# A change to a kernel

A Trainium2 kernel in raw Bass for eight cores. Each change is traced through the code before it is run; then its result is given, and at the end why.

## The inputs

From the reference program:

~~~python
D_MODEL = 1024
BATCH = 1
SEQ = 1024
DEPTH = 2
DEC_BATCH = 8
DEC_SEQ = 4
PAST_LEN = 4096
PAGE_SIZE = 128
D_CONV_A = D_MODEL // 2
D_CONV_B = D_MODEL // 2
CONV_A_WIDTH = 31
CONV_B_WIDTH = 3
N_HEADS = 8
Q_LORA = 384
KV_LORA = 256
QK_NOPE = 128
QK_ROPE = 64
V_DIM = 128
ROPE_THETA = 10000.0
SM_SCALE = (QK_NOPE + QK_ROPE) ** -0.5
Q_BLOCK = 128
D_FF = -(-8 * D_MODEL // (3 * 256)) * 256
N_CONV_LAYERS = (DEPTH + 1) // 2
N_MLA_LAYERS = DEPTH // 2
RMS_EPS = 1e-6
LN_EPS = 1e-5
kernel_name = "hybrid_conformer_shortconv_mla_decoder_step"
~~~

The reference program's inputs, by name, type and shape, before any split over the cores:

~~~text
x_prompt: float32 [1, 1024, 1024]
x_sample: float32 [8, 4, 1024]
state_conv_a: float32 [1, 8, 30, 512]
state_conv_b: float32 [1, 8, 2, 512]
cache_kv_latent: float32 [1, 320, 128, 256]
cache_k_rope: float32 [1, 320, 128, 64]
page_table: int32 [8, 32]
mix_pre_gain: float32 [2, 1024]
mix_post_gain: float32 [2, 1024]
ffn_pre_gain: float32 [2, 1024]
ffn_post_gain: float32 [2, 1024]
w_ffn_gate: float32 [2, 1024, 2816]
w_ffn_up: float32 [2, 1024, 2816]
w_ffn_down: float32 [2, 2816, 1024]
w_in_conv: float32 [1, 1024, 2560]
conv_a_w: float32 [1, 31, 512]
conv_a_b: float32 [1, 512]
ln_a_gain: float32 [1, 512]
ln_a_bias: float32 [1, 512]
conv_b_w: float32 [1, 3, 512]
w_out_conv: float32 [1, 1024, 1024]
w_in_mla: float32 [1, 1024, 704]
q_norm_gain: float32 [1, 384]
w_uq: float32 [1, 384, 1536]
kv_norm_gain: float32 [1, 256]
w_uk: float32 [1, 256, 8, 128]
w_uv: float32 [1, 256, 8, 128]
w_o_mla: float32 [1, 1024, 1024]
~~~

## The kernel

This version passes the check below. Parts that the changes do not touch are left out, as marked.

~~~python
from contextlib import ExitStack
import numpy as np
import concourse.bass as bass
from concourse import mybir
F32 = mybir.dt.float32
F32R = mybir.dt.float32r
I32 = mybir.dt.int32
U32 = mybir.dt.uint32
ALU = mybir.AluOpType
ACT = mybir.ActivationFunctionType
AX_X = mybir.AxisListType.X
CORES = 8
# ... lines 13 to 22 left out
PAIR, GW = 340, 348
ALL_GROUPS = [slice(0, PAIR), slice(PAIR, 2 * PAIR), slice(2 * PAIR, TOKENS)]
D = 1024
DC = D // P
# ... lines 27 to 42 left out
ROW_MIX_PRE, ROW_MIX_POST, ROW_FFN_PRE, ROW_FFN_POST = 0, 16, 32, 48
# ... lines 44 to 51 left out
def split_product(pe, out, w_hi, w_lo, x_hi, x_lo, chunks, part=None):
# ... lines 53 to 59 left out
        self.groups = groups
        self.widths = [s.stop - s.start for s in groups]
        self.gw, self.tokens = max(self.widths), groups[-1].stop
class Norm:
# ... lines 64 to 66 left out
        sem = lambda n: nc.alloc_semaphore(f"{n}_{tag}")
        half = max((unit[3] + 1) // 2 for unit in units) * c.gw
        squares, self.rstd = space or [ctx.enter_context(nc.sbuf_tensor(f"norm_{n}_{tag}", [P, size], F32))[:]
                                       for n, size in (("squares", 2 * half), ("rstd", c.gw))]
        self.squares = [squares[:, j * half:(j + 1) * half].rearrange("p (k n) -> p k n", n=c.gw) for j in range(2)]
        self.total = total or ctx.enter_context(nc.psum_tensor(f"total_{tag}", [P, c.gw], F32))
        self.ready = ready or (lambda eng, g: None)
# ... lines 74 to 77 left out
    def count(self, u, kind):
        kinds = ("pre", "late") if kind in ("pre", "late") else (kind,)
        return sum(unit[1] in kinds for unit in self.units[:u + 1])
# ... lines 81 to 97 left out
    def wait_unit(self, eng, u):
        kind = self.units[u][1]
        if kind == "plain":
            eng.wait_ge(self.scaled, u + 1)
        else:
            for part in (self.residual_pool, self.residual_dve) if kind == "post" else (self.lo_pool, self.lo_dve):
                eng.wait_ge(part, self.count(u, kind))
# ... lines 105 to 119 left out
        (first, rest), chunks = self.squares, self.units[u][3]
# ... lines 121 to 153 left out
    def scale(self, dve, u, between=lambda: None):
# ... lines 155 to 181 left out
    def share(self, eng, u, part):
# ... lines 183 to 189 left out
        elif kind in ("pre", "late"):
            if kind == "late" and col is not None:
                if part:
                    for i, done in enumerate((self.lo_pool, self.lo_dve)):
                        eng.wait_ge(self.hi_set, 2 * self.count(u, kind) - 1 + i)
                        for k in range(*self.shares(u)[i]):
                            ins = eng.scalar_tensor_tensor(out=c.lo[:, k, at], in0=dst[:, k, at], scalar=c.param[:, col + k:col + k + 1],
# ... lines 197 to 218 left out
class Stream:
    def __init__(self, nc, c, tag, views, slots, first=0, gains=lambda n: None, whole=lambda n: True, released=None):
        self.c, self.views, self.slots, self.first, self.gains, self.whole = c, views, slots, first, gains, whole
        self.released = released or (lambda n: (self.lo_set, self.whole_count(n)))
        sem = lambda n: nc.alloc_semaphore(f"weights_{n}_{tag}")
        self.landed = [sem(f"landed{r}") for r in range(len(c.raw))]
        self.hi_set, self.lo_set, self.folded = sem("hi"), sem("lo"), sem("folded")
# ... lines 226 to 229 left out
    def landed_count(self, n):
        return 16 * sum(len(self.copies(i)) for i in range(n, self.first - 1, -len(self.landed)))
# ... lines 232 to 243 left out
        eng.wait_ge(self.folded, sum(self.gains(i) is not None for i in range(self.first, n + 1)))
# ... lines 245 to 252 left out
    def low(self, pool, n):
        s, r = self.slots(n), n % len(self.landed)
        pool.wait_ge(self.hi_set, self.whole_count(n))
        pool.tensor_tensor(self.c.w_lo[s][:], self.c.raw[r][:], self.c.w_hi[s][:].bitcast(F32), ALU.subtract).then_inc(self.lo_set, 1)
# ... lines 257 to 259 left out
    def product(self, pe, out, n, c, g, part=None):
# ... lines 261 to 270 left out
RAW = 3
# ... lines 272 to 283 left out
LOAD_RING, LOAD_LEAD, SPREADS = 4, 1, 2
TILES = QT + 1
def front_stage(nc, c, t):
    mix = c.acc
    with ExitStack() as ctx:
        sb = lambda n, s, d=F32: ctx.enter_context(nc.sbuf_tensor(n, s, d))
        sem = lambda n: nc.alloc_semaphore(n)
        ps = lambda n, s: ctx.enter_context(nc.psum_tensor(n, s, F32))
# ... lines 292 to 300 left out
        mean, rstd = flat[:, rest:rest + GW], [flat[:, rest + (1 + g) * GW:rest + (2 + g) * GW] for g in range(GROUPS)]
# ... lines 302 to 305 left out
        done, taken = sem("projected"), sem("products_taken")
# ... lines 307 to 309 left out
        early_hi, silu_done = sem("first_mix_hi"), sem("ln_silu_done")
# ... lines 311 to 317 left out
        stream = Stream(nc, c, "conv", conv_and_out_views(t), lambda n: n % RAW if n < CONV_BLOCKS else OUT_SLOT[n - CONV_BLOCKS])
# ... lines 319 to 331 left out
        landed = [sem(f"rows{i}_landed") for i in range(LOAD_RING)]
# ... lines 333 to 338 left out
        normed, operand_hi, operand_lo = sem("rows_normed"), sem("normed_hi_set"), sem("normed_lo_set")
# ... lines 340 to 492 left out
        def _(act):
# ... lines 494 to 529 left out
            def silu(g):
                act.wait_ge(scaled, g + 1)
                for k in range(CC):
                    act.activation(mix[:, k, c.groups[g]], mix[:, k, c.groups[g]], ACT.Silu, bias=c.param[:, ROW_LN_B + k:ROW_LN_B + k + 1],
                                   scale=c.param[:, ROW_LN_G + k:ROW_LN_G + k + 1]).then_inc(silu_done, 1)
# ... lines 535 to 649 left out
        def _(dve):
# ... lines 651 to 703 left out
            def norm_rows(i):
# ... lines 705 to 709 left out
                for k in range(DC):
                    ins = dve.scalar_tensor_tensor(out=mix[:, k, at], in0=c.y[:, k, at], scalar=c.param[:, ROW_MIX_PRE + k:ROW_MIX_PRE + k + 1],
# ... lines 712 to 758 left out
def out_stage(nc, c, t):
# ... lines 760 to 765 left out
    with ExitStack() as ctx:
        sb = lambda n, s, d=F32: ctx.enter_context(nc.sbuf_tensor(n, s, d))
        sem = lambda n: nc.alloc_semaphore(n)
        more = [[sb(f"w_out_{n}{j}", [P, DC, P], F32R) for j in range(3)] for n in ("hi", "lo")]
# ... lines 770 to 774 left out
        done, taken, hi_set, lo_pool, lo_dve = sem("out_done"), sem("out_taken"), sem("mix_hi"), sem("mix_lo_pool"), sem("mix_lo_dve")
        turned, turned_kept, stored = sem("state_turned"), sem("state_kept"), c.stored
        def ready(eng, g):
            eng.wait_ge(taken, max(n for n, x in enumerate(tiles) if x[1] == g) + 1)
        norm = Norm(nc, ctx, c, "out0", [(G0, "post", c.acc, DC, ROW_MIX_POST, c.acc), (G0, "pre", c.y, DC, ROW_FFN_PRE, c.acc),
                                         (G1, "post", c.acc, DC, ROW_MIX_POST, c.acc)],
                    space=(squares[:], sb("out_rstd", [P, GW])[:]), ready=ready, folds=2)
        views, ffn = conv_and_out_views(t), ffn_views(t, 0)
        stream = Stream(nc, c, "out", lambda raw, n: views(raw, n) if n < CONV_BLOCKS + DC else ffn(raw, n - CONV_BLOCKS - DC),
                        lambda n: OUT_SLOT[n - CONV_BLOCKS] if n < CONV_BLOCKS + DC else FFN_FIRST_SLOTS[n - CONV_BLOCKS - DC], first=CONV_BLOCKS + 2,
                        gains=lambda n: ffn_gains(n - CONV_BLOCKS - DC) if n >= CONV_BLOCKS + DC else None)
# ... lines 786 to 862 left out
        def _(pool):
            def low(g):
                pool.wait_ge(hi_set, 2 * g - 1)
                pool.tensor_tensor(c.lo[:, 0:POOL, c.groups[g]], c.acc[:, 0:POOL, c.groups[g]], c.hi[:, 0:POOL, c.groups[g]].bitcast(F32),
                                   ALU.subtract).then_inc(lo_pool, 1)
# ... lines 868 to 896 left out
FFN_PAIRS = FC // 2
FIRST_UNIT, LAST_UNIT = 2, FC - 1
# ... lines 899 to 907 left out
    what, f = FFN_SEQ[n]
# ... lines 909 to 927 left out
        what, f = FFN_SEQ[n]
# ... lines 929 to 932 left out
class OwnQueries:
    PIECES = GROUPS + 1
    def __init__(self, nc, norm, c, own, stream, first, bank, space):
        sem = lambda n: nc.alloc_semaphore(f"own_{n}")
        self.norm, self.c, self.own, self.stream, self.first = norm, c, own, stream, first
# ... lines 938 to 944 left out
        own.acc, own.y_kept, self.rstd = places
        self.picked, self.done, self.root_picked = sem("tokens_picked"), sem("queries_done"), sem("inverse_roots_picked")
# ... lines 947 to 962 left out
    def pe(self, pe):
# ... lines 964 to 969 left out
        mm.then_inc(self.done, 1)
    def dve(self, dve):
        dve.wait_ge(self.done, 1)
        dve.wait_ge(self.root_picked, self.PIECES)
        dve.tensor_tensor(self.own.acc, self.bank, self.rstd.to_broadcast([P, QC, OWN_TOKENS]), ALU.mult)
# ... lines 975 to 992 stand in the diff
    order = [(f, g) for g in range(G) for f in (0, 1)]
    at = {x: n for n, x in enumerate(order)}
    FIRST = len(order)
    def before(f, g):
        return at[f - 1, g] + 1
    def count(groups, f, g):
        return at[f, g] + 1 if f < FIRST_UNIT else FIRST + G * (f - FIRST_UNIT) + groups(f).index(g) + 1
    def silu_groups(f):
        return (G1, G0, LATE_GROUP) if f == LAST_UNIT else (LATE_GROUP, G0, G1)
    hidden_groups = silu_groups
    def split_groups(f):
# ... lines 1004 to 1007 left out
    LAST_DOWN = (FFN_PAIRS - 1) * DC * G
    with ExitStack() as ctx:
        sb = lambda n, s, d=F32: ctx.enter_context(nc.sbuf_tensor(n, s, d))
        sem = lambda n: nc.alloc_semaphore(n)
        ps = lambda n: ctx.enter_context(nc.psum_tensor(n, [P, 512], F32))
        hi_slots, lo_slots = c.w_hi, c.w_lo
        c.w_hi, c.w_lo = hi_slots + [sb("w_down_hi", [P, DC, P], F32R)], lo_slots + [sb("w_down_lo", [P, DC, P], F32R)]
        hidden = sb("hidden", [P, max(TOKENS, DC * OWN_TOKENS)])
# ... lines 1016 to 1020 left out
        gate_bank, up_bank, down_bank = [ps(f"gate_bank{g}") for g in range(G)], [ps(f"up_bank{g}") for g in range(G)], [ps(f"down_bank{j}") for j in range(2)]
        bank_a, bank_b, bank_c, side = gate_bank[G0], up_bank[G0], gate_bank[G1], up_bank[G1]
        gate_done, up_done, silu_done, hidden_set = sem("gate_done"), sem("up_done"), sem("silu_done"), sem("hidden_set")
        gate_scaled, silu_scaled = sem("gate_scaled"), sem("silu_scaled")
        hid_hi_set, hid_lo_set, down_done, down_added = sem("hidden_hi_set"), sem("hidden_lo_set"), sem("down_done"), sem("down_added")
        key_done, key_taken = sem("keys_done"), sem("keys_taken")
        part_hi, part_lo, weights_summed = sem("part_hi_set"), sem("part_lo_set"), sem("weights_summed")
# ... lines 1028 to 1033 stand in the diff
            eng.wait_ge(down_added, down_at[FFN_PAIRS - 1, DC - 1, g] + 1)
        units = [(g, "post", c.acc, DC, ROW_FFN_POST, c.acc) for g in range(G)] + [(g, "late", c.y, DC, None, c.y) for g in range(G)]
        LATE = G
        SUM_BEHIND = (4, 7, KEY_BLOCKS * G - 1)
        key_norm = Norm(nc, ctx, c, "key0", units, space, gate_bank[0], summed)
# ... lines 1039 to 1043 left out
        stream = Stream(nc, c, "ffn", ffn_views(t, 0), ffn_slot, first=2, gains=ffn_gains, whole=whole_block, released=released)
        BLOCKS = len(FFN_SEQ) + KEY_BLOCKS
        queries = OwnQueries(nc, key_norm, c, own, stream, BLOCKS, down_bank[0], hidden)
        block = ctx.enter_context(nc.Block())
        last_banks = down_bank + [bank_c, bank_b, side, up_bank[LATE_GROUP], gate_bank[LATE_GROUP]]
# ... lines 1049 to 1056 stand in the diff
            what, f = FFN_SEQ[n]
            if what == "down":
                if f < 2:
                    return (gate_done, up_done)[f], at[1, G - 1] + 1
                return down_done, f // 2 * DC * G
            return ()
# ... lines 1063 to 1069 stand in the diff
            return len(JOINED) * (f - FIRST_UNIT) + joined_order(f).index(what) + 1
        def token_sum_count(what):
            return TOKEN_SUMS.index(what) + 1
        def token_split_count(what):
            return TOKEN_SPLITS.index(what) + 1
# ... lines 1075 to 1084 left out
        pair0, pair1 = c.groups[G0], c.groups[G1]
# ... lines 1086 to 1089 left out
        b11, b12, b21, b22 = c.acc[:, LOW_K, pair0], c.acc[:, LOW_K, pair1], c.acc[:, HIGH_K, pair0], c.acc[:, HIGH_K, pair1]
# ... lines 1091 to 1095 left out
        def raw_part(part, f):
            gate, up = (c.raw[block_at[what, f] % RAW] for what in ("gate", "up"))
            return {"A11": gate[:, LOW_K, :], "A12": gate[:, HIGH_K, :], "A21": up[:, LOW_K, :], "A22": up[:, HIGH_K, :],
                    "S2": gate[:, LOW_K, :], "S4": gate[:, HIGH_K, :], "S3": up[:, LOW_K, :], "S1": up[:, HIGH_K, :]}[part]
        def part_place(part, f):
            if part in SUM_PARTS:
# ... lines 1102 to 1107 stand in the diff
                stream.load(sp, n)
            sp.wait_ge(unit_done, unit_count(LAST_UNIT, "P3"))
            for g in range(G):
                sp.dma_start(c.y[:, :, c.groups[g]], t["spill"][:, :, c.groups[g]]).then_inc(y_back[g], 16)
            for n in range(BLOCKS, BLOCKS + QC):
                stream.load(sp, n)
        @block.tensor
        def _(pe):
            def half(f, g, name, bank, used, done):
                stream.wait(pe, block_at[name, f])
# ... lines 1118 to 1120 left out
            def gate(f, g):
# ... lines 1122 to 1124 left out
            def down(n):
                q, m, g = down_tiles[n]
                slots = [ffn_slot(block_at["down", 2 * q + j]) for j in range(2)]
                stream.wait(pe, block_at["down", 2 * q + 1])
                pe.wait_ge(hid_lo_set, count(split_groups, 2 * q + 1, g))
                if n >= LAST_DOWN:
                    if n - LAST_DOWN >= len(last_banks):
                        pe.wait_ge(down_added, n - len(last_banks) + 1)
# ... lines 1133 to 1140 stand in the diff
                              lambda k: hid_hi[:, k, c.groups[g]], lambda k: hid_lo[:, k, c.groups[g]], 2).then_inc(down_done, 1)
            def operand(k, g):
                return (lambda j: c.hi[:, k, c.groups[g]][:, j, :]), (lambda j: c.lo[:, k, c.groups[g]][:, j, :])
            def token_sum(what):
                return (lambda j: sum_hi_at[what][:, j, :]), (lambda j: sum_lo_chunk(what, j))
            def product(f, part, x, bank, first=True, last=True):
                hi, lo = part_place(part, f)
# ... lines 1148 to 1154 left out
            def unit(f):
# ... lines 1156 to 1158 left out
                for what in unit_order(f):
# ... lines 1160 to 1173 left out
                    elif what == "P4":
                        if f == FIRST_UNIT:
                            pe.wait_ge(sum_lo, token_split_count("T4"))
                        pe.wait_ge(joined, joined_count(f, "U2"))
                        mm = product(f, "A22", token_sum("T4"), b)
                    elif what == "P5":
                        if f == FIRST_UNIT:
                            pe.wait_ge(silu_done, count(silu_groups, f - 1, G1))
                            pe.wait_ge(sum_lo, token_split_count("T1"))
                        else:
                            pe.wait_ge(hidden_set, count(hidden_groups, f - 1, G1))
                        mm = product(f, "S1", token_sum("T1"), cc)
                    elif what == "P7":
# ... lines 1187 to 1192 stand in the diff
                    elif what == "P3":
# ... lines 1194 to 1204 stand in the diff
            for f, g in order:
                if f == 0 and g:
                    norm.wait_group(pe, g)
                gate(f, g)
                if (f, g) == (0, 0):
# ... lines 1210 to 1225 left out
            for n, (b, g) in enumerate(key_tiles):
# ... lines 1227 to 1229 left out
                if n < len(key_banks):
                    pe.wait_ge(down_added, len(down_tiles))
                else:
                    pe.wait_ge(key_taken, n - len(key_banks) + 1)
                stream.product(pe, key_banks[n % len(key_banks)][:, 0:c.widths[g]], len(FFN_SEQ) + b, c, g).then_inc(key_done, 1)
                if n == 1:
                    key_norm.sum(pe, G - 1)
                if n in SUM_BEHIND:
                    key_norm.sum(pe, LATE + SUM_BEHIND.index(n))
            queries.pe(pe)
        @block.scalar
        def _(act):
# ... lines 1242 to 1247 stand in the diff
                    return
                act.wait_ge(gate_done, at[f, g] + 1)
                if f:
                    act.wait_ge(hid_lo_set, before(f, g))
                act.activation(hidden[:, c.groups[g]], gate_bank[g][:, 0:c.widths[g]], ACT.Silu).then_inc(silu_done, 1)
            def silu_in_place(f, g):
                act.wait_ge(joined, joined_count(f, ("C11", "C12")[g]))
                act.activation(hidden[:, c.groups[g]], hidden[:, c.groups[g]], ACT.Silu).then_inc(silu_done, 1)
            def split(f, g):
                act.wait_ge(hidden_set, count(hidden_groups, f, g))
                if f >= FIRST_UNIT:
                    act.wait_ge(down_done, f // 2 * DC * G)
                act.copy(hid_hi[:, f % 2, c.groups[g]], hidden[:, c.groups[g]]).then_inc(hid_hi_set, 1)
            def keep_first(f):
                act.wait_ge(unit_done, unit_count(f, "P1"))
                act.wait_ge(hid_lo_set, count(split_groups, f - 1, G0))
                act.copy(hidden[:, pair0], bank_a[:, 0:PAIR]).then_inc(first_kept, 1)
            def part_high(part, f):
                if part in SUM_PARTS:
                    act.wait_ge(weights_summed, weight_sum_count(f, part))
                    i = len(SUM_PARTS) * (f - FIRST_UNIT) + SUM_PARTS.index(part) - len(sum_ring)
                    if i >= 0:
# ... lines 1270 to 1288 stand in the diff
            norm.square(act, 0)
            high(block_at["gate", 1])
            high(block_at["up", 1])
            norm.root(act, 0)
            silu(0, 0)
# ... lines 1294 to 1299 left out
            silu(0, 1)
            norm.high(act, 2)
            split(0, 1)
            norm.square(act, 2)
            act.dma_start(t["spill"], c.y[:]).then_inc(y_spilled, 16)
# ... lines 1305 to 1335 stand in the diff
                    split(f, G1)
                else:
                    for g in split_groups(f):
                        split(f, g)
            f = LAST_UNIT
# ... lines 1341 to 1372 left out
        def _(pool):
            def part_low(part, f):
                hi, lo = part_place(part, f)
                pool.wait_ge(part_hi, part_count(f, part))
                pool.tensor_tensor(lo, raw_part(part, f), hi.bitcast(F32), ALU.subtract).then_inc(part_lo, 1)
            def low(what, f):
                stream.low(pool, block_at[what, f])
            low("gate", 1)
            low("up", 1)
# ... lines 1382 to 1397 stand in the diff
                    part_low(part, f + 1)
            part_low("S4", LAST_UNIT)
            low("down", LAST_UNIT - 1)
            low("down", LAST_UNIT)
# ... lines 1402 to 1418 left out
        def _(dve):
            def scale_gate(f):
                part, n = c.groups[LATE_GROUP], c.widths[LATE_GROUP]
                if f < FIRST_UNIT:
# ... lines 1423 to 1429 stand in the diff
            def scale_silu(f):
                part, n = c.groups[LATE_GROUP], c.widths[LATE_GROUP]
                dve.wait_ge(silu_done, count(silu_groups, f, LATE_GROUP))
                dve.tensor_tensor(hidden[:, part], hidden[:, part], norm.rstd[:, 0:n], ALU.mult).then_inc(silu_scaled, 1)
            def multiply(f, g):
                up = up_bank[g][:, 0:c.widths[g]]
                if f >= FIRST_UNIT and g == G0:
                    dve.wait_ge(joined, joined_count(f, "C21"))
                    up = bank_b[:, 0:PAIR]
                elif f >= FIRST_UNIT and g == G1:
                    dve.wait_ge(joined, joined_count(f, "C22"))
                    up = bank_c[:, 0:PAIR]
                elif f >= FIRST_UNIT:
# ... lines 1443 to 1449 stand in the diff
                dve.tensor_tensor(hidden[:, c.groups[g]], up, hidden[:, c.groups[g]], ALU.mult).then_inc(hidden_set, 1)
            def low(f, g):
                dve.wait_ge(hid_hi_set, count(split_groups, f, g))
                dve.tensor_tensor(hid_lo[:, f % 2, c.groups[g]], hidden[:, c.groups[g]], hid_hi[:, f % 2, c.groups[g]].bitcast(F32),
# ... lines 1454 to 1460 stand in the diff
                    dve.wait_ge(hid_lo_set, count(split_groups, f - 1, G1))
                    ins = dve.tensor_tensor(second, b, first, ALU.add)
# ... lines 1463 to 1469 stand in the diff
                    ins = dve.tensor_tensor(second, cc, second, ALU.add)
                elif what == "C22":
                    dve.wait_ge(joined, joined_count(f, "U3"))
                    ins = dve.tensor_tensor(cc, cc, between, ALU.add)
                elif what == "C21":
                    dve.wait_ge(unit_done, unit_count(f, "P4"))
                    dve.wait_ge(joined, joined_count(f, "U3"))
                    ins = dve.tensor_tensor(b, b, between, ALU.add)
                elif what == "C11":
                    dve.wait_ge(unit_done, unit_count(f, "P2"))
                    dve.wait_ge(first_kept, f - FIRST_UNIT + 1)
                    ins = dve.tensor_tensor(first, a, first, ALU.add)
                else:
                    dve.wait_ge(unit_done, unit_count(f, "P3"))
                    dve.wait_ge(joined, joined_count(f, "W"))
                    ins = dve.tensor_tensor(second, d, second, ALU.add)
# ... lines 1486 to 1496 stand in the diff
                    dve.tensor_tensor(into, raw_part("S1", f), raw_part("A11", f), ALU.subtract).then_inc(weights_summed, 1)
                else:
                    dve.wait_ge(weights_summed, weight_sum_count(f, "S2"))
                    dve.tensor_tensor(into, raw_part("A12", f), raw_part("S2", f), ALU.subtract).then_inc(weights_summed, 1)
            def token_sum_low(what):
                dve.wait_ge(sum_hi, token_split_count(what))
                if what == "T3":
                    dve.wait_ge(norm.summed, 3)
                for k, lo in sum_lo_at[what]:
                    ins = dve.tensor_tensor(lo, sum_raw[what][:, k, :], sum_hi_at[what][:, k, :].bitcast(F32), ALU.subtract)
                ins.then_inc(sum_lo, 1)
            def add(n):
                q, m, g = down_tiles[n]
                dve.wait_ge(down_done, n + 1)
                out, part = c.acc[:, m, c.groups[g]], bank_of_down(n)[:, 0:c.widths[g]]
# ... lines 1512 to 1517 stand in the diff
                    dve.tensor_tensor(out, out, part, ALU.add).then_inc(down_added, 1)
            norm.fold(dve, 0)
            norm.scale(dve, 0, lambda: multiply(0, 0))
            norm.fold(dve, 1)
# ... lines 1522 to 1527 left out
            multiply(0, 1)
            norm.share(dve, 2, 1)
            low(0, 1)
            multiply(1, 1)
# ... lines 1532 to 1560 stand in the diff
                    multiply(f, G0)
                    join("C12", f)
                    low(f, G0)
                    multiply(f, G1)
                    low(f, G1)
# ... lines 1566 to 1577 left out
            f = LAST_UNIT
            for what in ("U2", "U3", "W", "C22", "C21", "C12"):
                join(what, f)
            multiply(f, G1)
            join("C11", f)
# ... lines 1583 to 1590 stand in the diff
                add(n)
                if n == LAST_DOWN + DC + 2:
                    key_norm.fold(dve, 0)
                if n == LAST_DOWN + DC + 4:
                    key_norm.scale(dve, 0)
# ... lines 1596 to 1623 left out
def latent_stage(nc, c, own, t, k):
    with ExitStack() as ctx:
        sb = lambda n, s, d=F32: ctx.enter_context(nc.sbuf_tensor(n, s, d))
        sem = lambda n: nc.alloc_semaphore(n)
# ... lines 1628 to 1714 left out
def query_stage(nc, c, own, t, k):
    RING = 6
    with ExitStack() as ctx:
        sb = lambda n, s, d=F32: ctx.enter_context(nc.sbuf_tensor(n, s, d))
        sem = lambda n: nc.alloc_semaphore(n)
# ... lines 1720 to 1725 left out
        consts, done, kept = sem("own_rope_consts"), sem("query_done"), {"act": sem("query_kept_act"), "dve": sem("query_kept_dve")}
# ... lines 1727 to 1821 left out
def attention_stage(nc, c, own, t, k):
    with ExitStack() as ctx:
        sb = lambda n, s, d=F32: ctx.enter_context(nc.sbuf_tensor(n, s, d))
        sem = lambda n: nc.alloc_semaphore(n)
        ps = lambda n, s: ctx.enter_context(nc.psum_tensor(n, s, F32))
# ... lines 1827 to 1886 left out
        def _(act):
# ... lines 1888 to 1894 left out
            def keep_out(g):
                act.wait_ge(out_turned, g + 1)
                for l in range(LC):
                    at = KV_LORA + l * P
                    ins = act.copy(own.o_lat[:, l, :, g * k.per:(g + 1) * k.per],
# ... lines 1900 to 1947 left out
def sample_stage(nc, c, own, t, k):
    PER = 4
# ... lines 1950 to 1953 left out
    with ExitStack() as ctx:
        sb = lambda n, s, d=F32: ctx.enter_context(nc.sbuf_tensor(n, s, d))
        sem = lambda n: nc.alloc_semaphore(n)
        ps = lambda n, s: ctx.enter_context(nc.psum_tensor(n, s, F32))
# ... lines 1958 to 2077 left out
        def keep(eng, who, copy, key, dst, view=lambda b: b[:]):
# ... lines 2079 to 2132 left out
def own_layer_stage(nc, c, t):
    RING = 4
    PAIRS = FC // 2
    PER = 3
    BANKS = -(-DC // PER)
    N = c.tokens
    HALF = DC // 2
    with ExitStack() as ctx:
        sb = lambda n, s, d=F32: ctx.enter_context(nc.sbuf_tensor(n, s, d))
        sem = lambda n: nc.alloc_semaphore(n)
        ps = lambda n, s: ctx.enter_context(nc.psum_tensor(n, s, F32))
        value = sb("own_value", [P, HEADS, N])
        w_gate, w_up = ([sb(f"w_{n}{s}", [P, DC, 2 * P]) for s in range(RING)] for n in ("gate", "up"))
        w_down = [sb(f"w_down{s}", [P, 2, D]) for s in range(RING)]
        hidden = [sb(f"own_hidden{s}", [P, N]) for s in range(2)]
        rows, squares = sb("out_rows", [P, 2, D]), sb("own_norm_squares", [P, DC, N])
        rstd, out_rstd, primer = sb("own_norm_rows", [P, N])[:], sb("out_norm_columns", [P, 2]), sb("root_primer", [P, 2])
        chunk_bank = [ps(f"chunks{b}", [P, PER, N]) for b in range(BANKS)]
        pair_bank = ps("own_pairs", [P, 4, 512])
        gate_bank, up_bank = [pair_bank[:, s, :] for s in (0, 1)], [pair_bank[:, s, :] for s in (2, 3)]
        total = ps("own_total", [P, 512])
        sample_total = chunk_bank[0][0:SAMPLE, 0, 0:1]
        landed = {n: [sem(f"w_{n}{s}_landed") for s in range(RING)] for n in ("gate", "up", "down")}
# ... lines 2156 to 2160 left out
        gate_scaled, silu_scaled = sem("own_gate_scaled"), sem("own_silu_scaled")
        gate_done, up_done, silu_done, hidden_set, down_done = (sem(f"own_{n}") for n in ("gate_done", "up_done", "silu_done", "hidden_set", "down_done"))
# ... lines 2163 to 2195 left out
        def _(pe):
# ... lines 2197 to 2226 left out
            def down(f):
# ... lines 2228 to 2232 left out
                for m in range(DC):
                    first, last = m % PER == 0, m == in_bank(m // PER).stop - 1
# ... lines 2235 to 2313 left out
        def _(dve):
            def gain_chunks(b, gain, squared, done):
                dve.wait_ge(squared, b + 1)
                for m in chunk_range(b):
                    ins = dve.tensor_scalar(c.acc[:, m, :], place(m), gain[m], None, ALU.mult)
# ... lines 2319 to 2358 left out
def trunk(nc, t):
# ... lines 2360 to 2362 left out
    with ExitStack() as ctx:
        sb = lambda n, s, d=F32: ctx.enter_context(nc.sbuf_tensor(n, s, d))
        c.ident, c.ones, c.eps = sb("ident_sb", [P, P]), sb("ones_sb", [P, P]), sb("rms_and_layer_eps", [P, 2])
        c.param = sb("params", [P, PARAM_ROWS])
        own.ident, own.ones, own.eps, own.param = c.ident, c.ones, c.eps, c.param
        c.acc = sb("summed", [P, DC, TOKENS])
# ... lines 2369 to 2372 left out
            c.hi, c.lo = (lsb(f"operand_{n}", [P, DC, TOKENS], F32R) for n in ("hi", "lo"))
            c.raw = [lsb(f"w_raw{j}", [P, DC, P]) for j in range(RAW)]
            c.w_hi, c.w_lo = ([lsb(f"w_{n}{j}", [P, DC, P], F32R) for j in range(RAW)] for n in ("hi", "lo"))
# ... lines 2376 to 2400 left out
            k.cache_landed = [nc.alloc_semaphore(f"cache_{n}_landed") for n in ("first", "second", "rope")]
# ... lines 2402 to 2406 left out
        own.acc = sb("own_summed", [P, DC, OWN_TOKENS])
# ... lines 2408 to 2450 left out
    split = ("x_prompt", "x_sample", "state_conv_a", "state_conv_b", "page_table")
# ... lines 2452 to 2479 left out
~~~

## The check

Each version is built for the chip and then run in the instruction-level simulator with its race detector on. The run must end, and the outputs must be finite and agree with the reference within bounds. A version can fail by a data race, a semaphore race, a deadlock, NaN or inf, wrong values, a read of memory that it has not written, or a refusal by the build. The simulator fills memory that was never written with NaN and refuses most reads of bytes that still belong to an earlier tile.

## Change 1, to the kernel above

~~~diff
--- before.py
+++ after.py
@@ -975,18 +975,22 @@
 HALF = DC // 2
 LOW_K, HIGH_K = slice(0, HALF), slice(HALF, DC)
 PARTS = ("A21", "A22", "S1", "A11", "S2", "A12", "S3", "S4")
+PARTS_AT_START = ("A21", "A22", "A11", "A12", "S1", "S2", "S3", "S4")
 SUM_PARTS = ("S2", "S1", "S3", "S4")
 WEIGHT_SUMS = ("S1", "S3", "S2", "S4")
 TOKEN_SUMS, TOKEN_SPLITS = ("T3", "T1", "T2", "T4"), ("T3", "T2", "T4", "T1")
 UNIT = ("P1", "P6", "P5", "P7", "G2U", "P4", "G2G", "P2", "P3")
+UNIT_AT_START = ("G2U", "G2G", "P1", "P6", "P5", "P7", "P4", "P2", "P3")
 UNIT_AT_END = ("P1", "P6", "P5", "P7", "G2U", "P4", "P3", "P2", "G2G")
 USED_BY = {"S2": "P6", "S1": "P5", "S3": "P7", "S4": "P3"}
-LAST_USE = {"A11": "G2G", "A21": "G2U", "A22": "P4", "A12": "P2"}
+USERS = {"A11": ("P1", "G2G"), "A21": ("G2U",), "A22": ("G2U", "P4"), "A12": ("G2G", "P2")}
 JOINED, JOINED_AT_END = ("U2", "U3", "W", "C22", "C21", "C11", "C12"), ("U2", "U3", "W", "C22", "C21", "C12", "C11")
+def part_order(f):
+    return PARTS_AT_START if f == FIRST_UNIT else PARTS
 def joined_order(f):
     return JOINED_AT_END if f == LAST_UNIT else JOINED
 def unit_order(f):
-    return UNIT_AT_END if f == LAST_UNIT else UNIT
+    return UNIT_AT_END if f == LAST_UNIT else UNIT_AT_START if f == FIRST_UNIT else UNIT
 def ffn_stage(nc, c, own, t):
     G = GROUPS
     G0, G1, LATE_GROUP = range(G)
@@ -1028,6 +1032,7 @@
         tokens_summed, sum_hi, sum_lo = sem("tokens_summed"), sem("token_sum_hi_set"), sem("token_sum_lo_set")
         unit_done, first_kept, joined = sem("unit_product_done"), sem("first_product_kept"), sem("products_joined")
         y_spilled, y_back = sem("residual_spilled"), [sem(f"residual_back{g}") for g in range(G)]
+        normed, again_hi, again_pool, again_dve = sem("late_group_normed"), sem("late_hi_again"), sem("late_lo_again_pool"), sem("late_lo_again_dve")
         norm = Norm(nc, ctx, c, "ffn0", [(1, "pre", c.y, DC, ROW_FFN_PRE, c.acc), (2, "post", c.acc, DC, ROW_MIX_POST, c.acc),
                                          (2, "late", c.y, DC, ROW_FFN_PRE, c.y)], space, down_bank[0], folds=2)
         def summed(eng, g):
@@ -1049,8 +1054,9 @@
         key_banks = gate_bank[1:] + up_bank + down_bank[1:]
         key_tiles = [(b, g) for g in range(G) for b in range(KEY_BLOCKS)]
         block_at = {x: n for n, x in enumerate(FFN_SEQ)}
+        three = down_bank + [side]
         def bank_of_down(n):
-            return last_banks[(n - LAST_DOWN) % len(last_banks)] if n >= LAST_DOWN else down_bank[n % 2]
+            return last_banks[(n - LAST_DOWN) % len(last_banks)] if n >= LAST_DOWN else three[n % len(three)]
         def slot_free(n):
             if n >= len(FFN_SEQ):
                 return (((unit_done, unit_count(LAST_UNIT, UNIT_AT_END[-1])),) * 2 + ((down_done, len(down_tiles)),))[n - len(FFN_SEQ)]
@@ -1063,7 +1069,7 @@
         def unit_count(f, what):
             return len(UNIT) * (f - FIRST_UNIT) + unit_order(f).index(what) + 1
         def part_count(f, part):
-            return len(PARTS) * (f - FIRST_UNIT) + PARTS.index(part) + 1
+            return len(PARTS) * (f - FIRST_UNIT) + part_order(f).index(part) + 1
         def weight_sum_count(f, part):
             return len(WEIGHT_SUMS) * (f - FIRST_UNIT) + WEIGHT_SUMS.index(part) + 1
         def joined_count(f, what):
@@ -1102,6 +1108,10 @@
                 return sum_ring[(len(SUM_PARTS) * (f - FIRST_UNIT) + SUM_PARTS.index(part)) % len(sum_ring)]
             s, k = (GATE_SLOT if part[1] == "1" else UP_SLOT), (LOW_K if part[2] == "1" else HIGH_K)
             return c.w_hi[s][:, k, :], c.w_lo[s][:, k, :]
+        def late_again(eng, k, highs, done):
+            eng.wait_ge(again_hi, highs)
+            late = c.groups[LATE_GROUP]
+            eng.tensor_tensor(c.lo[:, k, late], c.acc[:, k, late], c.hi[:, k, late].bitcast(F32), ALU.subtract).then_inc(done, 1)
         @block.sync
         def _(sp):
             for n in range(2, BLOCKS):
@@ -1133,8 +1143,11 @@
                     else:
                         pe.wait_ge(down_added, LAST_DOWN)
                         pe.wait_ge(hidden_set, count(hidden_groups, LAST_UNIT, (G0, G0, G1, G0, G1, LATE_GROUP, LATE_GROUP)[n - LAST_DOWN]))
-                elif n >= 2:
-                    pe.wait_ge(down_added, n - 1)
+                else:
+                    if n >= len(three):
+                        pe.wait_ge(down_added, n - len(three) + 1)
+                    if three[n % len(three)] is side:
+                        pe.wait_ge(joined, joined_count(2 * q + 2, "C12"))
                 cut = slice(m * P, (m + 1) * P)
                 flat = [[w[s][:].rearrange("p k n -> p (k n)")[:, cut] for s in slots] for w in (c.w_hi, c.w_lo)]
                 split_product(pe, bank_of_down(n)[:, 0:c.widths[g]], lambda k: flat[0][k], lambda k: flat[1][k],
@@ -1187,6 +1200,8 @@
                         if f == FIRST_UNIT:
                             pe.wait_ge(hidden_set, count(hidden_groups, f - 1, G1))
                             pe.wait_ge(sum_lo, token_split_count("T3"))
+                        elif f % 2:
+                            pe.wait_ge(down_added, f // 2 * DC * G)
                         else:
                             pe.wait_ge(joined, joined_count(f - 1, "C12"))
                         mm = product(f, "S3", token_sum("T3"), d)
@@ -1194,11 +1209,17 @@
                         pe.wait_ge(joined, joined_count(f, "U3"))
                         mm = product(f, "S4", operand(HIGH_K, G1), d)
                     elif what == "G2G":
-                        pe.wait_ge(gate_scaled, f)
+                        if f <= FIRST_UNIT + 1:
+                            pe.wait_ge(gate_scaled, f)
+                        else:
+                            pe.wait_ge(silu_done, count(silu_groups, f - 1, LATE_GROUP))
                         product(f, "A11", operand(LOW_K, LATE_GROUP), gate_late, True, False)
                         mm = product(f, "A12", operand(HIGH_K, LATE_GROUP), gate_late, False, True)
                     else:
                         pe.wait_ge(hidden_set, count(hidden_groups, f - 1, LATE_GROUP))
+                        if f == FIRST_UNIT + 1:
+                            pe.wait_ge(again_pool, 1)
+                            pe.wait_ge(again_dve, 1)
                         product(f, "A21", operand(LOW_K, LATE_GROUP), up_late, True, False)
                         mm = product(f, "A22", operand(HIGH_K, LATE_GROUP), up_late, False, True)
                     mm.then_inc(unit_done, 1)
@@ -1242,6 +1263,11 @@
             def high(n):
                 stream.high(act, n, *slot_free(n))
             def silu(f, g):
+                if g == LATE_GROUP and f > FIRST_UNIT:
+                    act.wait_ge(unit_done, unit_count(f, "G2G"))
+                    act.wait_ge(joined, joined_count(f, "C21"))
+                    act.activation(hidden[:, c.groups[g]], gate_bank[g][:, 0:c.widths[g]], ACT.Silu).then_inc(silu_done, 1)
+                    return
                 if g == LATE_GROUP:
                     act.wait_ge(gate_scaled, f + 1)
                     act.activation(hidden[:, c.groups[g]], hidden[:, c.groups[g]], ACT.Silu).then_inc(silu_done, 1)
@@ -1270,19 +1296,21 @@
                         act.wait_ge(unit_done, unit_count(FIRST_UNIT + i // len(SUM_PARTS), USED_BY[SUM_PARTS[i % len(SUM_PARTS)]]))
                     else:
                         act.wait_ge(y_spilled, 16)
+                        act.wait_ge(normed, 1)
                 else:
                     n = block_at["gate" if part[1] == "1" else "up", f]
                     act.wait_ge(stream.landed[n % RAW], stream.landed_count(n))
                     if f == FIRST_UNIT:
                         act.wait_ge(gate_done if part[1] == "1" else up_done, at[0, LATE_GROUP] + 1)
                     else:
-                        act.wait_ge(unit_done, unit_count(f - 1, LAST_USE[part]))
+                        act.wait_ge(unit_done, max(unit_count(f - 1, x) for x in USERS[part]))
                 act.copy(part_place(part, f)[0], raw_part(part, f)).then_inc(part_hi, 1)
             def token_sum_high(what):
                 act.wait_ge(tokens_summed, token_sum_count(what))
                 if what == "T2":
                     act.wait_ge(y_spilled, 16)
                     norm.wait_unit(act, 2)
+                    act.wait_ge(normed, 1)
                 if what == "T1":
                     act.wait_ge(up_done, at[1, G1] + 1)
                 act.copy(sum_hi_at[what], sum_raw[what]).then_inc(sum_hi, 1)
@@ -1305,31 +1333,40 @@
             silu(1, 1)
             split(1, 1)
             norm.root(act, 2)
-            for what in TOKEN_SPLITS:
-                token_sum_high(what)
             silu(0, LATE_GROUP)
+            token_sum_high("T3")
             split(0, LATE_GROUP)
-            for part in ("A21", "A22", "S1", "A11"):
+            token_sum_high("T2")
+            for part in ("A21", "A22"):
                 part_high(part, FIRST_UNIT)
             silu(1, LATE_GROUP)
-            for part in ("S2", "A12", "S3"):
+            for part in ("A11", "A12"):
+                part_high(part, FIRST_UNIT)
+            token_sum_high("T4")
+            token_sum_high("T1")
+            split(1, LATE_GROUP)
+            for part in ("S1", "S2", "S3"):
                 part_high(part, FIRST_UNIT)
             high(block_at["down", 0])
-            split(1, LATE_GROUP)
             for f in range(FIRST_UNIT, LAST_UNIT):
+                if f == FIRST_UNIT:
+                    silu(f, LATE_GROUP)
+                    for k in (LOW_K, HIGH_K):
+                        act.copy(c.hi[:, k, c.groups[LATE_GROUP]], c.acc[:, k, c.groups[LATE_GROUP]]).then_inc(again_hi, 1)
                 keep_first(f)
                 part_high("S4", f)
                 high(block_at["down", f - 1])
                 for part in ("A21", "A22", "S1", "A11"):
                     part_high(part, f + 1)
-                silu(f, LATE_GROUP)
-                part_high("S2", f + 1)
+                if f > FIRST_UNIT:
+                    silu(f, LATE_GROUP)
                 if f % 2:
                     split(f, LATE_GROUP)
+                part_high("S2", f + 1)
                 silu_in_place(f, G0)
-                part_high("A12", f + 1)
                 if f % 2:
                     split(f, G0)
+                part_high("A12", f + 1)
                 part_high("S3", f + 1)
                 silu_in_place(f, G1)
                 if f % 2:
@@ -1382,16 +1419,19 @@
             for u in range(3):
                 norm.share(pool, u, 0)
             norm.wait_unit(pool, 0)
+            norm.wait_unit(pool, 2)
             pool.tensor_tensor(b22, b22, b12, ALU.subtract).then_inc(tokens_summed, 1)
             pool.tensor_tensor(b12, b12, b11, ALU.subtract).then_inc(tokens_summed, 1)
             pool.wait_ge(tokens_summed, token_sum_count("T1"))
             pool.tensor_tensor(b11, b22, b11, ALU.add).then_inc(tokens_summed, 1)
             pool.wait_ge(tokens_summed, token_sum_count("T2"))
             pool.tensor_tensor(b21, b21, b11, ALU.subtract).then_inc(tokens_summed, 1)
-            for part in PARTS[:PARTS.index("S4")]:
+            for part in PARTS_AT_START[:PARTS_AT_START.index("S4")]:
                 part_low(part, FIRST_UNIT)
             low("down", 0)
             for f in range(FIRST_UNIT, LAST_UNIT):
+                if f == FIRST_UNIT:
+                    late_again(pool, LOW_K, 1, again_pool)
                 part_low("S4", f)
                 low("down", f - 1)
                 for part in PARTS[:PARTS.index("S4")]:
@@ -1423,7 +1463,6 @@
                     dve.wait_ge(gate_done, at[f, LATE_GROUP] + 1)
                 else:
                     dve.wait_ge(unit_done, unit_count(f, "G2G"))
-                    dve.wait_ge(joined, joined_count(f, "C21"))
                 if f:
                     dve.wait_ge(hid_lo_set, count(split_groups, f - 1, LATE_GROUP))
                 dve.tensor_tensor(hidden[:, part], gate_bank[LATE_GROUP][:, 0:n], norm.rstd[:, 0:n], ALU.mult).then_inc(gate_scaled, 1)
@@ -1443,7 +1482,7 @@
                     dve.wait_ge(unit_done, unit_count(f, "G2U"))
                 else:
                     dve.wait_ge(up_done, at[f, g] + 1)
-                if g == LATE_GROUP:
+                if g == LATE_GROUP and f <= FIRST_UNIT:
                     dve.wait_ge(silu_scaled, f + 1)
                 else:
                     dve.wait_ge(silu_done, count(silu_groups, f, g))
@@ -1454,7 +1493,8 @@
                                   ALU.subtract).then_inc(hid_lo_set, 1)
             def join(what, f):
                 a, b, cc, d = (x[:, 0:PAIR] for x in (bank_a, bank_b, bank_c, side))
-                first, second, between = hidden[:, pair0], hidden[:, pair1], hidden[:, 2 * PAIR:3 * PAIR]
+                first, second = hidden[:, pair0], hidden[:, pair1]
+                between = b12[:, 0, :] if f == FIRST_UNIT else hidden[:, 2 * PAIR:3 * PAIR]
                 if what == "U2":
                     dve.wait_ge(unit_done, unit_count(f, "P6"))
                     dve.wait_ge(first_kept, f - FIRST_UNIT + 1)
@@ -1463,7 +1503,10 @@
                 elif what == "U3":
                     dve.wait_ge(unit_done, unit_count(f, "P7"))
                     dve.wait_ge(joined, joined_count(f, "U2"))
-                    dve.wait_ge(hid_lo_set, count(split_groups, f - 1, LATE_GROUP))
+                    if f == FIRST_UNIT:
+                        dve.wait_ge(sum_lo, len(TOKEN_SUMS))
+                    else:
+                        dve.wait_ge(hid_lo_set, count(split_groups, f - 1, LATE_GROUP))
                     ins = dve.tensor_tensor(between, d, second, ALU.add)
                 elif what == "W":
                     dve.wait_ge(unit_done, unit_count(f, "P5"))
@@ -1486,11 +1529,13 @@
                 ins.then_inc(joined, 1)
             def sum_weights(part, f):
                 into = raw_part(part, f)
-                ready = {"S1": "A22", "S3": "A11", "S2": "A11", "S4": "A12"}[part]
+                ready = {"S1": "A22", "S3": "A22", "S2": "A11", "S4": "A12"}[part]
                 dve.wait_ge(part_lo, part_count(f, ready))
                 if part == "S1":
                     dve.tensor_tensor(into, raw_part("A21", f), raw_part("A22", f), ALU.add).then_inc(weights_summed, 1)
                 elif part == "S3":
+                    n = block_at["gate", f]
+                    dve.wait_ge(stream.landed[n % RAW], stream.landed_count(n))
                     dve.tensor_tensor(into, raw_part("A11", f), raw_part("A21", f), ALU.subtract).then_inc(weights_summed, 1)
                 elif part == "S2":
                     dve.wait_ge(weights_summed, weight_sum_count(f, "S1"))
@@ -1512,6 +1557,8 @@
                 if q == 0:
                     norm.wait_group(dve, g)
                     dve.wait_ge(sum_lo, len(TOKEN_SUMS))
+                    dve.wait_ge(again_pool, 1)
+                    dve.wait_ge(again_dve, 1)
                     dve.tensor_copy(out, part).then_inc(down_added, 1)
                 else:
                     dve.wait_ge(down_added, down_at[q - 1, m, g] + 1)
@@ -1532,29 +1579,38 @@
             low(1, 1)
             norm.fold(dve, 2)
             norm.invert(dve, 2)
-            for what in TOKEN_SPLITS:
-                token_sum_low(what)
             scale_gate(0)
+            for k in range(DC):
+                ins = dve.scalar_tensor_tensor(out=c.acc[:, k, c.groups[LATE_GROUP]], in0=c.y[:, k, c.groups[LATE_GROUP]],
+                                               scalar=c.param[:, ROW_FFN_PRE + k:ROW_FFN_PRE + k + 1], in1=norm.rstd[:, 0:c.widths[LATE_GROUP]],
+                                               op0=ALU.mult, op1=ALU.mult)
+            ins.then_inc(normed, 1)
             scale_silu(0)
             multiply(0, LATE_GROUP)
             low(0, LATE_GROUP)
-            sum_weights("S1", FIRST_UNIT)
             scale_gate(1)
             scale_silu(1)
-            for part in ("S3", "S2"):
+            for what in ("T3", "T2"):
+                token_sum_low(what)
+            multiply(1, LATE_GROUP)
+            low(1, LATE_GROUP)
+            for part in ("S1", "S3", "S2"):
                 sum_weights(part, FIRST_UNIT)
-            multiply(1, LATE_GROUP)
+            for what in ("T4", "T1"):
+                token_sum_low(what)
             sum_weights("S4", FIRST_UNIT)
-            low(1, LATE_GROUP)
+            scale_gate(FIRST_UNIT)
+            scale_silu(FIRST_UNIT)
+            multiply(FIRST_UNIT, LATE_GROUP)
+            late_again(dve, HIGH_K, 2, again_dve)
             for f in range(FIRST_UNIT, LAST_UNIT):
                 for what in ("U2", "U3", "W", "C22", "C21"):
                     join(what, f)
-                sum_weights("S1", f + 1)
-                scale_gate(f)
-                scale_silu(f)
-                multiply(f, LATE_GROUP)
-                for part in ("S3", "S2"):
+                for part in ("S1", "S3"):
                     sum_weights(part, f + 1)
+                if f > FIRST_UNIT:
+                    multiply(f, LATE_GROUP)
+                sum_weights("S2", f + 1)
                 join("C11", f)
                 if f % 2:
                     low(f, LATE_GROUP)
@@ -1583,8 +1639,6 @@
             low(f, G1)
             multiply(f, G0)
             low(f, G0)
-            scale_gate(f)
-            scale_silu(f)
             multiply(f, LATE_GROUP)
             low(f, LATE_GROUP)
             for n in range(LAST_DOWN, len(down_tiles)):
~~~

### Trace

1. The hunks in order.
   - Tables: `PARTS_AT_START`, `UNIT_AT_START`, and `USERS` in place of `LAST_USE`.
   - Semaphores `normed`, `again_hi`, `again_pool`, `again_dve`.
   - Down bank ring of three, including `side` (`up_bank[G1]`); `part_count` by `part_order`.
   - Helper `late_again`, writing `c.lo` late.
   - PE waits for `side`, P7, G2G, G2U.
   - ACT: `silu` for f > 2 reads the gate bank directly; `part_high` and `token_sum_high` wait on `normed`; start order changed; `c.hi` late rewritten.
   - Pool: one more wait, new part order, `late_again` on LOW_K.
   - DVE: C21 wait leaves `scale_gate`; `between` moves to `b12[:, 0, :]` at f=2; S3 readiness changes; `add` gets two waits; `c.acc` late written; new start and loop order.

2. Sizes. Late width is 348 (GW), so TOKENS is 1028. D_FF = 2816, FC = 22, LAST_UNIT = 21, FFN_PAIRS = 11, LAST_DOWN = 240. No new SBUF or PSUM tensor. Four semaphores are added; the total lies in unseen lines.

3. Do the counters match issue order? ACT highs at f=2: A21, A22, A11, A12, S1, S2, S3, then S4 in the loop. Pool takes `PARTS_AT_START[:7]`, then S4, the same. DVE sums S1, S3, S2, S4, which is WEIGHT_SUMS. Token splits on ACT and DVE both run T3, T2, T4, T1. All counts agree.

4. Can the start order lock? ACT `silu(0, LATE)` needs gate_scaled 1, which `scale_gate(0)` gives. ACT T3 needs only the pool. `split(0, LATE)` needs `multiply(0, LATE)`, which DVE reaches after `normed`. T2 needs `normed`, already issued. `silu(1, LATE)` needs gate_scaled 2; DVE `scale_gate(1)` needs `low(0, LATE)`, fed by that split. DVE T3 and T2 lows precede `multiply(1, LATE)`, and ACT has issued both. `split(1, LATE)` follows T4 and T1 highs; DVE `low(1, LATE)` comes before S1, while ACT S1 follows the split. No cycle.

5. Is the `c.acc` late write ordered? It reads `c.y` late and `norm.rstd`. ACT's square of unit 2 needs a complete residual, so the mixing reads of `c.acc` late should be over by `norm.invert(dve, 2)`; the lines inside Norm are left out. `c.y` is reused by T2 and the sum ring, and both now have `act.wait_ge(normed, 1)` beside `y_spilled`. `then_inc` sits on the eighth instruction only; ScalarE/VectorE queues are strict FIFO by the Trainium skill's "PSUM — Partial Sum Buffer" page, and the increment fires on completion.

6. The `rstd` read follows `invert` on the same engine. Could it be stale? The Trainium skill's "VectorE: DVE Perf Modes" page says the DRAIN after every DVE op does not make such a read safe. `invert`'s body is left out, so any wait inside is unseen. `scale_gate(0)` now comes directly behind it and itself waits for `gate_done`, which need not imply invert. This cannot be settled from the printed lines.

7. Unit 2, PE. G2U waits hidden_set(1, LATE), so `up_bank[LATE]` has been read. G2G waits gate_scaled 2, so the gate bank has been read. A21/A22 then A11/A12 lows arrive in that order. `scale_gate(2)` waits unit_done for G2G, which is 2 in the new order, and hid_lo_set 6. ACT `silu(2, LATE)` waits gate_scaled 3. `scale_silu(2)` waits silu_done 7; silu groups at f=2 begin with LATE, so 7 is right.

8. Rewriting `c.hi`/`c.lo` late: can PE still read the old ones? gate_scaled 3 implies G2G(2) finished, and G2U was earlier. ACT copies come after that; pool waits again_hi 1 (LOW_K), DVE waits 2. DVE's own `c.acc` write reaches `late_again` through `normed`, ACT, `again_hi`. G2U(3) waits both again semaphores, and G2G(3) is later on PE. `add` for q=0 also waits both before overwriting `c.acc`. This closes.

9. `between` at f=2 is `b12[:, 0, :]`, [P, 340]. Its T1 data is last read by the high and low of T1; U3 waits sum_lo 4. C22 and C21 wait for U3. A q=0 `add` to m=0, G1 comes later on DVE if adds follow C12, whose lines are left out; the `side` wait makes sense only that way. Hidden late at f=2 thus survives until its low, and U3(3) waits that low before overwriting.

10. `silu(f, LATE)`, f=3: waits unit_done G2G and joined C21, the last reader of `between`. The bank is rewritten by G2G(4), which waits silu_done(3, LATE). G2G(3) waits gate_scaled 3. At f=21 ACT's turn comes last, and last-bank index 6 waits hidden_set LATE. Unscaled gate and up are right, since the operands are now normalised.

11. `side` ring. n=2 waits joined C12(2), after P3 was consumed; n=26 waits C12(4) and down_added 24. P7(3) waits down_added 24, P7(4) waits C12(3), P7(21) waits 240. n=240 waits LAST_DOWN adds. Does the C12 wait lock? It needs P3 earlier on PE; P7's odd wait and split's `down_done` put the downs behind an even unit. PE's caller is left out. No two engines share the bank unordered.

12. Weight sums. S3 now waits A22's low (A21's too, being earlier) and gate landing, then writes up LOW_K. S1 has already read A21, and S2 overwrites A11 only after S3 on DVE and A11's low. Does landing of gate(f+1) need later DVE work? It rests on pool's release of the previous raw block, whose sums DVE issued in the prior trip. `USERS` maxima at f=2: A11 needs P1 (3), not G2G (2); A22 needs P4 (7). Both are covered.

13. Middle trip f=3. DVE: C21, S1(4), S3(4), `multiply(3, LATE)`, S2(4), C11. ACT: A21, A22, S1, A11 of 4, silu, split LATE, S2, silu G0, split G0, A12. Each ACT wait has its DVE source earlier: split LATE after multiply, S2 after the sum, G0 after C11. DVE `low(3, LATE)` after C11 has its split. No cycle. At f=20 the same loop feeds unit 21.

14. Operands: pool touches SBUF only; F32R outputs come from copy and subtract as elsewhere in the file. Nothing illegal appears.

15. Weighing. No fault is found in the printed lines. The riskiest new access is the rewrite of `c.hi`/`c.lo` late, closed by `again_hi` behind gate_scaled 3 and by the two waits at G2U(3). Remaining risk lies in left-out places: `invert`, raw releases, positions of adds. The version is expected to pass.

Verdict before the run: it passes the check (chance of passing: 80 in 100).

### Result

The version passed the check. It also gave the right result on a Trainium2 chip.

## Why change 1 passed

A near version deadlocked:

~~~text
DeadlockException: Deadlock detected!
simulate(): machine quiescent with 18 timeline(s) still parked — deadlock:
  core 0 I-10160: parked on SemWait { wait: SyncWait { sync_type: semaphore, id: 115, ant_name: Some("weights_summed"), wait_mode: sem_ge_imm, wait_value: Some(1), wait_reg: None }, receive_overhead_ns: 4 }
  core 0 I-11190: parked on SemWait { wait: SyncWait { sync_type: semaphore, id: 113, ant_name: Some("part_hi_set"), wait_mode: sem_ge_imm, wait_value: Some(3), wait_reg: None }, receive_overhead_ns: 35 }
[cut]
~~~

From that version to this one:

~~~diff
--- before.py
+++ after.py
@@ -976,4 +976,5 @@
 LOW_K, HIGH_K = slice(0, HALF), slice(HALF, DC)
 PARTS = ("A21", "A22", "S1", "A11", "S2", "A12", "S3", "S4")
+PARTS_AT_START = ("A21", "A22", "A11", "A12", "S1", "S2", "S3", "S4")
 SUM_PARTS = ("S2", "S1", "S3", "S4")
 WEIGHT_SUMS = ("S1", "S3", "S2", "S4")
@@ -985,4 +986,6 @@
 USERS = {"A11": ("P1", "G2G"), "A21": ("G2U",), "A22": ("G2U", "P4"), "A12": ("G2G", "P2")}
 JOINED, JOINED_AT_END = ("U2", "U3", "W", "C22", "C21", "C11", "C12"), ("U2", "U3", "W", "C22", "C21", "C12", "C11")
+def part_order(f):
+    return PARTS_AT_START if f == FIRST_UNIT else PARTS
 def joined_order(f):
     return JOINED_AT_END if f == LAST_UNIT else JOINED
@@ -1067,5 +1070,5 @@
             return len(UNIT) * (f - FIRST_UNIT) + unit_order(f).index(what) + 1
         def part_count(f, part):
-            return len(PARTS) * (f - FIRST_UNIT) + PARTS.index(part) + 1
+            return len(PARTS) * (f - FIRST_UNIT) + part_order(f).index(part) + 1
         def weight_sum_count(f, part):
             return len(WEIGHT_SUMS) * (f - FIRST_UNIT) + WEIGHT_SUMS.index(part) + 1
@@ -1331,15 +1334,19 @@
             split(1, 1)
             norm.root(act, 2)
-            for what in TOKEN_SPLITS:
-                token_sum_high(what)
             silu(0, LATE_GROUP)
+            token_sum_high("T3")
             split(0, LATE_GROUP)
-            for part in ("A21", "A22", "S1", "A11"):
+            token_sum_high("T2")
+            for part in ("A21", "A22"):
                 part_high(part, FIRST_UNIT)
             silu(1, LATE_GROUP)
-            for part in ("S2", "A12", "S3"):
+            for part in ("A11", "A12"):
+                part_high(part, FIRST_UNIT)
+            token_sum_high("T4")
+            token_sum_high("T1")
+            split(1, LATE_GROUP)
+            for part in ("S1", "S2", "S3"):
                 part_high(part, FIRST_UNIT)
             high(block_at["down", 0])
-            split(1, LATE_GROUP)
             for f in range(FIRST_UNIT, LAST_UNIT):
                 if f == FIRST_UNIT:
@@ -1420,5 +1427,5 @@
             pool.wait_ge(tokens_summed, token_sum_count("T2"))
             pool.tensor_tensor(b21, b21, b11, ALU.subtract).then_inc(tokens_summed, 1)
-            for part in PARTS[:PARTS.index("S4")]:
+            for part in PARTS_AT_START[:PARTS_AT_START.index("S4")]:
                 part_low(part, FIRST_UNIT)
             low("down", 0)
~~~

The place most easily broken is the three-queue start at `FIRST_UNIT`. DVE reaches `sum_weights("S1", FIRST_UNIT)` only after `scale_silu(1)` and `low(1, LATE_GROUP)`. The first waits for ACT's `silu(1, LATE_GROUP)`, the second for `split(1, LATE_GROUP)`. The ACT list now issues A21 and A22, that silu, A11 and A12, T4 and T1, that split, and only then S1.

The near version had `for part in ("A21", "A22", "S1", "A11")` ahead of the silu, and the split after S3. ACT's S1 high waits for `weights_summed` 1. DVE, whose lines the repair leaves alone, cannot pass `scale_silu(1)`, because it waits for the silu queued behind that high, so the S1 sum is never issued. The message fits: one instruction is parked on `weights_summed` 1, and one on `part_hi_set` 3, which is the pool's S1 low under the old `PARTS` order. It names no engine, but in the printed code `weights_summed` 1 is awaited only by ACT's S1 high and by DVE's S2 sum, and DVE reaches the latter only after its own S1 sum. The first parked line is therefore the S1 high. The late split would close a second cycle with `low(1, LATE_GROUP)`. `PARTS_AT_START`, `part_order`, `part_count` and the pool loop keep part numbers in step with the new ACT order.

The deciding rule comes from the code: a wait must not stand on an in-order queue ahead of work its producer needs.

The trace in hindsight. The forecast was right. Step 4 decided it: it walked ACT and DVE together and found silu(1), then the split, ahead of S1 on both sides. Step 3 supplied the matching part order. Recounted: hid_lo_set 6, silu_done 7, P1 at 3 and P4 at 7, down_added 24 and 240.

Steps 5 and 6 rested on the left-out Norm bodies, step 9 on the unseen placing of the adds, step 11 on the unseen caller of the downs, and step 12 on the raw releases. The pass settles these for the simulator. The chip's right result shows no harm from the `rstd` read in the run made; the wait inside `invert` remains unseen.

To carry over. When weight sums or splits are reordered at the start of a multi-engine pipeline, walk the ACT, DVE and Pool lists side by side, and check that each high copy waits only for a sum whose DVE predecessors need nothing queued later on ACT. Check too that the part counts follow the new order.
